# A change to a kernel

A Trainium2 kernel in Tile. Each change is traced through the code before it is run; then its result is given, and at the end why.

## The inputs

From the reference program:

~~~python
D_MODEL = 1024
BATCH = 1
SEQ = 256
DEPTH = 2
D_MIX = D_MODEL
CONV_CH = D_MIX // 2
SGU_CH = D_MIX - CONV_CH
CONV_GROUPS = 8
SGU_HEADS = 4
SGU_HEAD_DIM = SGU_CH // SGU_HEADS
CONV_WIDTH = 31
CHUNK = 128
D_IN = 2 * CONV_CH + 2 * SGU_CH
D_FF = 2816
N_EXPERTS = 8
TOP_K = 2
N_DENSE = (DEPTH + 1) // 2
N_MOE = DEPTH // 2
EPS = 1e-6
kernel_name = "hybrid_conv_gmlp_moe_block"
_drawn_inputs = setup_inputs
def setup_inputs(seed: int = 0) -> dict:
    key = jax.random.key(seed)
    ks = jax.random.split(key, 24)
    nrm = lambda k, shp, s: jax.random.normal(k, shp, jnp.float32) * s
    L = DEPTH
    return {
        "x": nrm(ks[0], (BATCH, SEQ, D_MODEL), 1.0),
        "norm_mix": 1.0 + nrm(ks[1], (L, D_MODEL), 0.05),
        "w_in": nrm(ks[2], (L, D_MODEL, D_IN), D_MODEL ** -0.5),
        "conv_w": nrm(ks[3], (L, CONV_WIDTH, 1, CONV_CH), CONV_WIDTH ** -0.5),
        "conv_b": nrm(ks[4], (L, CONV_CH), 0.02),
        "conv_ng": 1.0 + nrm(ks[5], (L, CONV_CH), 0.05),
        "conv_nb": nrm(ks[6], (L, CONV_CH), 0.02),
        "sgu_ng": 1.0 + nrm(ks[7], (L, SGU_CH), 0.05),
        "sgu_nb": nrm(ks[8], (L, SGU_CH), 0.02),
        "sgu_w": nrm(ks[9], (L, SGU_HEADS, CHUNK, CHUNK), CHUNK ** -0.5),
        "sgu_b": 1.0 + nrm(ks[10], (L, SGU_HEADS, CHUNK), 0.1),
        "w_out": nrm(ks[11], (L, D_MIX, D_MODEL), D_MIX ** -0.5),
        "norm_ffn": 1.0 + nrm(ks[12], (L, D_MODEL), 0.05),
        "ffn_wg": nrm(ks[13], (N_DENSE, D_MODEL, D_FF), D_MODEL ** -0.5),
        "ffn_wu": nrm(ks[14], (N_DENSE, D_MODEL, D_FF), D_MODEL ** -0.5),
        "ffn_wd": nrm(ks[15], (N_DENSE, D_FF, D_MODEL), D_FF ** -0.5),
        "moe_router": nrm(ks[16], (N_MOE, D_MODEL, N_EXPERTS), D_MODEL ** -0.5),
        "moe_wg": nrm(ks[17], (N_MOE, N_EXPERTS, D_MODEL, D_FF), D_MODEL ** -0.5),
        "moe_wu": nrm(ks[18], (N_MOE, N_EXPERTS, D_MODEL, D_FF), D_MODEL ** -0.5),
        "moe_wd": nrm(ks[19], (N_MOE, N_EXPERTS, D_FF, D_MODEL), D_FF ** -0.5),
        "norm_final": 1.0 + nrm(ks[20], (D_MODEL,), 0.05),
    }
def setup_inputs(seed=0):
    import zlib
    import numpy as np
    out = dict(_drawn_inputs(seed))
    spreads = {}
    factors = {'conv_nb': 3.632, 'sgu_nb': 3.929}
    for name, (base, spread) in spreads.items():
        noise = np.random.default_rng([zlib.crc32(name.encode()), seed]).standard_normal(out[name].shape)
        drawn = base * np.exp(spread * noise) if base else spread * noise
        out[name] = __import__('jax').numpy.asarray(drawn.astype(out[name].dtype))
    for name, factor in factors.items():
        out[name] = (out[name] * factor).astype(out[name].dtype)
    return out
~~~

## The kernel

This version passes the check below. Parts that the changes do not touch are left out, as marked.

~~~python
from contextlib import ExitStack
import concourse.bass as bass
import concourse.tile as tile
from concourse import mybir
from concourse._compat import with_exitstack
F32 = mybir.dt.float32
F32R = mybir.dt.float32r
I32 = mybir.dt.int32
AF = mybir.ActivationFunctionType
OP = mybir.AluOpType
AX = mybir.AxisListType
PSUM = bass.MemoryType.PSUM
P = 128
S = 256
NT = 2
D = 1024
KD = D // P
C = 512
NC4 = C // P
W = 31
PAD = W - 1
FF = 2816
KF = FF // P
E = 8
EPS = 1e-6
CHUNKS = [(0, 512), (512, 512), (1024, 512), (1536, 512), (2048, 512), (2560, 256)]
# ... lines 27 to 39 stand in the diff
    tc: tile.TileContext,
    x, norm_mix, w_in, conv_w, conv_b, conv_ng, conv_nb, sgu_ng, sgu_nb, sgu_w, sgu_b,
    w_out, norm_ffn, ffn_wg, ffn_wu, ffn_wd, moe_router, moe_wg, moe_wu, moe_wd, norm_final,
    out,
):
    nc = tc.nc
    V = nc.vector
    A = nc.scalar
    G = nc.gpsimd
    T = nc.tensor
    consts = ctx.enter_context(tc.tile_pool(name="consts", bufs=1))
    rawp = ctx.enter_context(tc.tile_pool(name="raw", bufs=RAW_BUFS))
    splitp = ctx.enter_context(tc.tile_pool(name="split", bufs=SPLIT_BUFS))
    mmp = ctx.enter_context(tc.tile_pool(name="mm", bufs=6, space=PSUM))
# ... lines 54 to 61 stand in the diff
        return trp.tile([P, 512], F32, name=name, tag="tr")
    units = []
    def col_units(w, c0, n, native=()):
        wv = w.rearrange("(k p) f -> p k f", p=P)
        per = 2048 // n
        ids = []
        for k0 in range(0, KD, per):
# ... lines 69 to 72 left out
    def row_units(w, k0, k1, native=False):
        wv = w.rearrange("(k p) f -> p k f", p=P)
        ids = []
# ... lines 76 to 80 left out
    plan = {}
    for l in range(2):
        for hf in range(2):
            plan[l, "gate", hf] = col_units(w_in[l], 512 + hf * 256, 256, NATIVE[l][f"gate{hf}"])
            plan[l, "a", hf] = col_units(w_in[l], hf * 256, 256, NATIVE[l][f"a{hf}"])
        for nm, c0 in (("v", 1536), ("u", 1024)):
# ... lines 87 to 89 left out
        if l == 0:
            for ci, (c0, n) in enumerate(CHUNKS):
                plan["fg", ci] = col_units(ffn_wg[0], c0, n)
                plan["fu", ci] = col_units(ffn_wu[0], c0, n)
            plan["fd"] = row_units(ffn_wd[0], 0, KF)
    for e in range(E):
        for ci, (c0, n) in enumerate(CHUNKS):
# ... lines 97 to 124 stand in the diff
        return ready.pop(i)
    bulk, side = [], []
    pace = dict(left=0.0, hold=0)
    def pop():
        if side and (pace["hold"] <= 0 or not bulk):
            cost, fn, pace["hold"] = side.pop(0)
        else:
            cost, fn = bulk.pop(0)
            pace["hold"] -= 1
        pace["left"] -= cost
        fn()
    def step(us):
        pace["left"] += us
        while (bulk or side) and pace["left"] > 0:
            pop()
        if not (bulk or side):
            pace["left"] = min(pace["left"], 0.0)
    done = set()
    def mark(name):
        return (0.0, lambda: done.add(name), 0)
    def need(name):
        while name not in done:
            pop()
        done.discard(name)
    def spend(us):
        pace["left"] -= us
    def flush():
        while bulk or side:
            pop()
        pace["left"] = 0.0
    def passes(bank, n, w, lo, xs_, c, t, first, last):
        sl = slice(t * P, (t + 1) * P)
        if lo is None:
            T.matmul(bank, xs_[2][:, c, sl], w, start=first, stop=last)
        else:
            T.matmul(bank, xs_[0][:, c, sl], w, start=first, stop=False)
            T.matmul(bank, xs_[0][:, c, sl], lo, start=False, stop=False)
            T.matmul(bank, xs_[1][:, c, sl], w, start=False, stop=last)
    def proj(ids, n, xs_, banks, mid=None):
        k = 0
        for j, i in enumerate(ids):
            hi, lo = unit(i)
            for q in range((2048 if lo is None else 1024) // n):
                for t, b in enumerate(banks):
                    ws = slice(q * n, (q + 1) * n)
                    passes(b[:, :n], n, hi[:, ws], None if lo is None else lo[:, ws], xs_, k, t, k == 0, k == KD - 1)
                k += 1
                step(len(banks) * n * (4 if lo is None else 3) / 2400)
            if mid is not None and j in mid:
                mid[j]()
    def down(ids, k0, as_, banks, first, last, mid=None, tail=0):
        k = k0
        nh = len(ids) - tail
        held = []
# ... lines 179 to 214 left out
    ident = consts.tile([P, P], F32, name="ident")
# ... lines 216 to 218 left out
    trim = consts.tile([P, P], F32, name="trim")
# ... lines 220 to 224 left out
    blk = consts.tile([P, P], F32, name="blk")
# ... lines 226 to 228 left out
    cen = consts.tile([P, P], F32, name="cen")
# ... lines 230 to 240 left out
    vt = consts.tile([P, 64], F32, name="vt")
    cwt = consts.tile([P, 2, W * NC4], F32, name="cwt")
    ps = tr_tile()
# ... lines 244 to 251 left out
    nc.scalar.dma_start(gfin, bass.AP(tensor=norm_final.tensor, offset=norm_final.offset, ap=[[0, P], [1, D]]))
    iot = consts.tile([P, P], F32, name="iot")
    gffn = consts.tile([P, D], F32, name="gffn")
    nc.scalar.dma_start(gffn, bass.AP(tensor=norm_ffn.tensor, offset=norm_ffn.offset + D, ap=[[0, P], [1, D]]))
# ... lines 256 to 266 left out
    smallp = ctx.enter_context(tc.tile_pool(name="small", bufs=2))
    def rsqrt_ops(o, v, n):
# ... lines 269 to 276 left out
        ops = [init, guess]
# ... lines 278 to 286 left out
    xp = tc.alloc_tile_pool(name="xt", bufs=1, side="right")
    class Stage:
        def __init__(self, g0, full, split=True):
            self.g0, self.full, self.split = g0, full, split
        def begin(self):
            self.xh = xp.tile([P, KD, S], F32R, name="xh") if self.split else None
            self.xl = xp.tile([P, KD, S], F32R, name="xl") if self.split else None
# ... lines 294 to 302 stand in the diff
                ps = transpose_pair(xs, k2)
                src += [(2 * k2 + q, ps[:, q * S:(q + 1) * S]) for q in range(2)]
            if self.split:
                for k, ps in src:
                    A.activation(self.xh[:, k], ps, AF.Copy, scale=vt[:, self.g0 + k:self.g0 + k + 1])
                for k, ps in src:
                    V.scalar_tensor_tensor(self.xl[:, k], ps, vt[:, self.g0 + k:self.g0 + k + 1], self.xh[:, k].bitcast(F32),
                                           op0=OP.mult, op1=OP.subtract)
                spend(1.6)
            if self.full:
                for k, ps in src:
                    g = vt[:, self.g0 + k:self.g0 + k + 1]
                    if dve:
                        V.tensor_scalar(self.xf[:, k], ps, g, None, op0=OP.mult)
                    else:
                        A.activation(self.xf[:, k], ps, AF.Copy, scale=g)
        def squares(self, h, pool):
            for t in range(NT):
# ... lines 321 to 327 stand in the diff
        def rstd(self):
            for op in self.rstd_ops():
                op()
        def second(self, pool):
            self.quad(1)
            self.squares(1, pool)
            self.pace_rstd()
        def pace_rstd(self):
            side.extend((0.2, op, 0) for op in self.rstd_ops())
            side.append(mark("r"))
    def transpose_pair(src, k2):
        ps = tr_tile()
        for q in range(2):
            for t in range(NT):
                T.transpose(ps[:, q * S + t * P:q * S + (t + 1) * P], src[:, t, (2 * k2 + q) * P:(2 * k2 + q + 1) * P], ident)
        return ps
    def residual(bk, h):
        for t in range(NT):
            sl = slice(h * 512, (h + 1) * 512)
            V.tensor_tensor(xs[:, t, sl], xs[:, t, sl], bk[t][h], op=OP.add)
    def handover(bk, nxt, pool):
        def right():
            residual(bk, 1)
            nxt.squares(0, pool)
        return dict(left=lambda: residual(bk, 0), half=lambda: nxt.quad(0), right=right)
    def split_ps(h, l, ps):
        A.activation(h, ps, AF.Copy)
        V.tensor_sub(l, ps, h.bitcast(F32))
# ... lines 356 to 362 stand in the diff
            cpad = pool.tile([P, NC4, PAD + S], F32, name="cpad")
            G.memset(cpad[:, :, :PAD], 0.0)
            sig = pool.tile([P, NT, C], F32, name="sig")
            cg = pool.tile([P, NT, C], F32, name="cg")
            u = pool.tile([P, NT, C], F32, name="u")
            v = pool.tile([P, NT, C], F32, name="v")
# ... lines 369 to 543 stand in the diff
            A.activation(sg[:, :n], pg[:, :n], AF.Silu)
            V.tensor_tensor(sg[:, :n], sg[:, :n], pu[:, :n], op=OP.mult)
        else:
            A.activation(sg[:, :n], pg[:, :n], AF.Silu, scale=g_scale)
            V.scalar_tensor_tensor(sg[:, :n], pu[:, :n], g_scale, sg[:, :n], op0=OP.mult, op1=OP.mult)
        return sg
    def dense(sg, nxt):
        with ExitStack() as c2:
            pool = c2.enter_context(tc.tile_pool(name="ffn", bufs=1))
            xt, r = sg.t, sg.r
            ah = pool.tile([P, KF, S], F32R, name="ah")
            al = pool.tile([P, KF, S], F32R, name="al")
            def transposes(ci, sgs):
                c0, n = CHUNKS[ci]
                for j2 in range(n // 256):
                    ps = tr_tile()
                    for q in range(2):
                        for t in range(NT):
                            o = j2 * 256 + q * P
                            T.transpose(ps[:, q * S + t * P:q * S + (t + 1) * P], sgs[t][:, o:o + P], ident)
                    k = c0 // P + j2 * 2
                    split_ps(ah[:, k:k + 2], al[:, k:k + 2], ps.rearrange("p (c s) -> p c s", c=2))
# ... lines 566 to 574 stand in the diff
                proj(plan["fu", ci], n, xt, pu)
                pend = (ci, [act_unit(pool, n, pg[t], pu[t], r[:, t:t + 1], "sg") for t in range(NT)])
            bk = [[mm_tile("pd") for _ in range(2)] for _ in range(NT)]
            ids = plan["fd"]
            down(ids[:4], 0, (ah, al), bk, True, False)
            transposes(*pend)
            down(ids[4:], 4, (ah, al), bk, False, True, handover(bk, nxt, pool), 4)
    def moe(sg):
        with ExitStack() as c2:
# ... lines 584 to 588 left out
            gate = pool.tile([P, NT, E], F32, name="gate")
# ... lines 590 to 595 left out
            g12 = pool.tile([P, 2, NT], F32, name="g12")
            cmax = pool.tile([P, 1], F32, name="cmax")
            rank = pool.tile([P, NT, E], F32, name="rank")
            sel = pool.tile([P, NT, E], F32, name="sel")
            lg = pool.tile([P, NT, E], F32, name="lg")
# ... lines 601 to 607 stand in the diff
                for t in range(NT):
                    V.tensor_tensor(xg_[:, t, cs], xs[:, t, cs], gffn[:, cs], op=OP.mult)
            sg.rstd()
            pl = tr_tile("plog")
            for t in range(NT):
                for k in range(KD):
# ... lines 614 to 768 left out
            def finish(t):
                ms = smallp.tile([P, 2], F32, name="fms")
                va = smallp.tile([P, 2], F32, name="fva")
                rf = smallp.tile([P, 1], F32, name="frs")
                for h2 in range(2):
                    sl = slice(h2 * 512, (h2 + 1) * 512)
                    sq = pool.tile([P, 512], F32, name="fsq", tag="msg", bufs=4)
# ... lines 776 to 779 left out
                for h2 in range(2):
                    sl = slice(h2 * 512, (h2 + 1) * 512)
                    V.scalar_tensor_tensor(xs[:, t, sl], xs[:, t, sl], rf, gfin[:, sl], op0=OP.mult, op1=OP.mult)
                    nc.sync.dma_start(ov[:, t, sl], xs[:, t, sl])
            for t in range(NT):
                finish(t)
# ... lines 786 to 800 stand in the diff
        dense(stages[1], stages[2])
    with manual(MANUAL[3]):
        mixer(1, stages[2], stages[3])
    with manual(MANUAL[4]):
        moe(stages[3])
_INS = ["x", "norm_mix", "w_in", "conv_w", "conv_b", "conv_ng", "conv_nb", "sgu_ng", "sgu_nb", "sgu_w", "sgu_b",
        "w_out", "norm_ffn", "ffn_wg", "ffn_wu", "ffn_wd", "moe_router", "moe_wg", "moe_wu", "moe_wd", "norm_final"]
_OUTS = [((1, S, D), "float32")]
def kernel(**inputs):
# ... lines 810 to 814 left out
    for name in _INS:
        a = _np.ascontiguousarray(inputs[name])
        arrays[f"in_{name}_dram"] = a
        args.append(nc.dram_tensor(f"in_{name}_dram", a.shape, mybir.dt.from_np(a.dtype), kind="ExternalInput").ap())
    for i, (shape, dtype) in enumerate(_OUTS):
        args.append(nc.dram_tensor(f"out_{i}_dram", shape, mybir.dt.from_np(_np.dtype(dtype)), kind="ExternalOutput").ap())
# ... lines 821 to 824 left out
~~~

## The check

Each version is built for the chip and then run in the instruction-level simulator with its race detector on. The run must end, and the outputs must be finite and agree with the reference within bounds. A version can fail by a data race, a semaphore race, a deadlock, NaN or inf, wrong values, a read of memory that it has not written, or a refusal by the build. The simulator fills memory that was never written with NaN and refuses most reads of bytes that still belong to an earlier tile. Tile gives a tile its slot at its first write; tiles of one tag take their slots in the order in which the code first writes them, while other ready work may be reordered; a deadlock over slots is found when the kernel is built. The race detector takes semaphore waits and drains, with what follows from them, as order. Queue order serves between TensorE's matmuls and transposes, except in the row-tile case below; on another engine it does not order a compute instruction's write after an earlier compute instruction's read, whatever the distance. It also counts as data races, when nothing orders them, two engines on one PSUM bank and 32-partition quadrant, reads included; two matmuls from different row tiles of one tiling mode into one bank and quadrant; and two Pool instructions in which different Q7 cores both read or both write the same 16 partitions, the cores being counted from each operand's start partition. A wait on an engine's compute instruction covers its earlier compute instructions. Most reads of SBUF or PSUM bytes last written under another tensor's name are refused, padding included.

## Change 1, to the kernel above

~~~diff
--- before.py
+++ after.py
@@ -27,13 +27,79 @@
 RAW_BUFS = 8
 SPLIT_BUFS = 5
 AHEAD = 3
-MANUAL = (0,0,0,0,0)
+MANUAL = (1, 1, 1, 1, 1)
 NATIVE = (
     dict(gate0=(), a0=(), gate1=(), a1=(), v=(0, 1, 2, 3), u=(0, 1, 2, 3)),
     dict(gate0=(), a0=(), gate1=(), a1=(), v=(0, 1, 2, 3), u=(0, 1, 2, 3)),
 )
 PE_TAPS = (2, 2, 2, 4)
-SGU_LAG = 2.0
+OC_FIRST = True
+class Schedule:
+    DELAY = dict(PE=0.2, DVE=0.13, ACT=0.2, SP=2.0)
+    TABLE = 1.28
+    def __init__(self):
+        self.ops, self.writer, self.readers = [], {}, {}
+    def add(self, eng, cost, fn, r=(), w=(), table=None, delay=None):
+        i = len(self.ops)
+        deps = set()
+        for b in r:
+            if b in self.writer:
+                deps.add(self.writer[b])
+        for b in w:
+            if b in self.writer:
+                deps.add(self.writer[b])
+            deps.update(self.readers.get(b, ()))
+        for b in r:
+            self.readers.setdefault(b, []).append(i)
+        for b in w:
+            self.writer[b] = i
+            self.readers[b] = []
+        deps.discard(i)
+        self.ops.append((eng, cost, fn, sorted(deps), table, self.DELAY[eng] if delay is None else delay))
+    def run(self, table=None):
+        n = len(self.ops)
+        users = [[] for _ in range(n)]
+        left = [len(o[3]) for o in self.ops]
+        for i, o in enumerate(self.ops):
+            for d in o[3]:
+                users[d].append(i)
+        path = [0.0] * n
+        for i in range(n - 1, -1, -1):
+            o = self.ops[i]
+            path[i] = o[1] + max((path[j] + (o[5] if self.ops[j][0] != o[0] or o[0] == "DVE" else 0.0) for j in users[i]), default=0.0)
+        clock = dict(PE=0.0, DVE=0.0, ACT=0.0, SP=0.0)
+        at = [0.0] * n
+        ready = {e: [] for e in clock}
+        for i in range(n):
+            if not left[i]:
+                ready[self.ops[i][0]].append(i)
+        for _ in range(n):
+            best = None
+            for e, q in ready.items():
+                if not q:
+                    continue
+                start = {}
+                for i in q:
+                    load = self.TABLE if e == "ACT" and self.ops[i][4] not in (None, table) else 0.0
+                    start[i] = max(clock[e], at[i]) + load
+                soon = min(start.values()) + 0.05
+                i = max((i for i in q if start[i] <= soon), key=lambda i: (path[i], -i))
+                if best is None or start[i] < best[0]:
+                    best = (start[i], e, i)
+            t0, e, i = best
+            eng, cost, fn, deps, tb, delay = self.ops[i]
+            ready[e].remove(i)
+            if tb is not None and e == "ACT":
+                table = tb
+            clock[e] = t0 + cost
+            fn()
+            for j in users[i]:
+                same = self.ops[j][0] == e and e != "DVE"
+                at[j] = max(at[j], t0 + cost + (0.0 if same else delay))
+                left[j] -= 1
+                if not left[j]:
+                    ready[self.ops[j][0]].append(j)
+        self.total = max(clock.values())
 @with_exitstack
 def hybrid_trunk(
     ctx: ExitStack,
@@ -54,8 +120,6 @@
     trp = ctx.enter_context(tc.tile_pool(name="tr", bufs=2, space=PSUM))
     xs = consts.tile([P, NT, D], F32, name="xs")
     xv = x[0].rearrange("(t p) d -> p t d", p=P)
-    for h in range(2):
-        nc.sync.dma_start(xs[:, :, h * 512:(h + 1) * 512], xv[:, :, h * 512:(h + 1) * 512])
     def mm_tile(name):
         return mmp.tile([P, 512], F32, name=name, tag="mm")
     def tr_tile(name="ptr"):
@@ -97,28 +161,39 @@
             plan["mg", e, ci] = col_units(moe_wg[0, e], c0, n)
             plan["mu", e, ci] = col_units(moe_wu[0, e], c0, n)
         plan["md", e] = row_units(moe_wd[0, e], 0, KF)
-    st = dict(next=0, raw=None)
-    ready = {}
+    st = dict(next=0, nraw=0, nsplit=0)
+    ready, rawof = {}, {}
+    def load_raw(i):
+        ap, h, n = units[i]
+        rawof[i] = rawp.tile([P, 2048], F32, name="wraw")
+        if h == 0:
+            rawof[i + 1] = rawof[i]
+        dst = rawof[i].rearrange("p (k f) -> p k f", f=n)
+        m = 2048 // n
+        cut = m // 2 if i == 0 else m
+        for q in range(0, m, cut):
+            nc.sync.dma_start(dst[:, q:q + cut], ap[:, q:q + cut])
+        if h == 2:
+            ready[i] = (rawof[i], None)
+    def split_hi(i):
+        h = units[i][1]
+        ready[i] = [splitp.tile([P, 1024], F32R, name="whi"), None]
+        A.activation(ready[i][0], rawof[i][:, h * 1024:(h + 1) * 1024], AF.Copy)
+    def split_lo(i):
+        h = units[i][1]
+        ready[i][1] = splitp.tile([P, 1024], F32R, name="wlo")
+        V.tensor_sub(ready[i][1], rawof[i][:, h * 1024:(h + 1) * 1024], ready[i][0].bitcast(F32))
     def unit_next():
         i = st["next"]
         st["next"] += 1
-        ap, h, n = units[i]
+        h = units[i][1]
         if h != 1:
-            st["raw"] = rawp.tile([P, 2048], F32, name="wraw")
-            dst = st["raw"].rearrange("p (k f) -> p k f", f=n)
-            m = 2048 // n
-            for q in (range(0, m, m // 2) if i == 0 else (0,)):
-                z = q + m // 2 if i == 0 else m
-                nc.sync.dma_start(dst[:, q:z], ap[:, q:z])
-        if h == 2:
-            ready[i] = (st["raw"], None)
-            return
-        src = st["raw"][:, h * 1024:(h + 1) * 1024]
-        hi = splitp.tile([P, 1024], F32R, name="whi")
-        lo = splitp.tile([P, 1024], F32R, name="wlo")
-        A.activation(hi, src, AF.Copy)
-        V.tensor_sub(lo, src, hi.bitcast(F32))
-        ready[i] = (hi, lo)
+            st["nraw"] += 1
+            load_raw(i)
+        if h != 2:
+            st["nsplit"] += 1
+            split_hi(i)
+            split_lo(i)
     def unit(i):
         while st["next"] <= min(i + AHEAD, len(units) - 1):
             unit_next()
@@ -294,9 +369,10 @@
             self.xf = xp.tile([P, KD, S], F32, name="xf") if self.full else None
             self.ms = smallp.tile([P, NT, 2], F32, name="ms")
             self.r = smallp.tile([P, NT], F32, name="rstd")
+            self.va = smallp.tile([P, 2, NT], F32, name="rms_v")
             self.t = (self.xh, self.xl, self.xf)
-        def quad(self, h, dve=False):
-            if h == 0:
+        def quad(self, h, dve=False, begin=True):
+            if h == 0 and begin:
                 self.begin()
             src = []
             for k2 in (2 * h, 2 * h + 1):
@@ -321,7 +397,7 @@
                 sq = pool.tile([P, 512], F32, name="sq_scr", bufs=1)
                 A.activation(sq, xs[:, t, h * 512:(h + 1) * 512], AF.Square, accum_out=self.ms[:, t, h:h + 1])
         def rstd_ops(self):
-            va = smallp.tile([P, 2, NT], F32, name="rms_v")
+            va = self.va
             return [lambda: V.tensor_scalar(va[:, 0], self.ms[:, :, 0], 1.0 / D, EPS, op0=OP.mult, op1=OP.add),
                     lambda: V.scalar_tensor_tensor(va[:, 1], self.ms[:, :, 1], 1.0 / D, va[:, 0], op0=OP.mult, op1=OP.add),
                     ] + rsqrt_ops(self.r, va[:, 1], NT)
@@ -356,7 +432,9 @@
     def mixer(l, sg, nxt):
         with ExitStack() as c2:
             pool = c2.enter_context(tc.tile_pool(name=f"mix{l}", bufs=1))
-            xt, r = sg.t, sg.r
+            xt, r = (sg.t, sg.r) if l else (None, None)
+            S_ = Schedule()
+            add = S_.add
             sgb = pool.tile([P, 2, C], F32, name="sgb")
             wst = pool.tile([P, 4, P], F32, name="wst")
             swr = pool.tile([P, 4, P], F32, name="swr")
@@ -369,175 +447,284 @@
             acc = pool.tile([P, NC4, S], F32, name="acc")
             xc = pool.tile([P, NC4, S], F32, name="xc")
             y = pool.tile([P, KD, S], F32, name="y")
-            def taps(c):
-                def tap(w):
-                    wv = cwt[:, l, w * NC4 + c:w * NC4 + c + 1]
-                    src = cpad[:, c, w:w + S]
-                    if w == 0:
-                        V.tensor_scalar(acc[:, c], src, wv, vt[:, 32 + 4 * l + c:33 + 4 * l + c], op0=OP.mult, op1=OP.add)
-                    else:
-                        V.scalar_tensor_tensor(acc[:, c], src, wv, acc[:, c], op0=OP.mult, op1=OP.add)
-                return [(0.4, lambda w=w: tap(w)) for w in range(W - PE_TAPS[c])]
-            late = []
-            chains = {}
-            def pe_conv(cs, ps):
-                for c, o in cs:
-                    m = PE_TAPS[c]
-                    for w in range(W - m, W):
-                        dg = pool.tile([P, P], F32, name="dg", bufs=4)
-                        A.activation(dg, cen, AF.Copy, scale=cwt[:, l, w * NC4 + c:w * NC4 + c + 1])
-                        T.matmul(ps[:, o:o + S], dg, cpad[:, c, w:w + S], start=(w == W - m), stop=False)
-                    T.matmul(ps[:, o:o + S], cen, acc[:, c], start=(m == 0), stop=True)
-            def conv_norm(c0, m, silu_late=False):
-                n = 4 * m
-                hold = {}
-                sqc = pool.tile([P, 2, S], F32, name="sqc")
-                va = smallp.tile([P, 8], F32, name="cvar")
-                rs = smallp.tile([P, 8], F32, name="crs")
-                rb = pool.tile([P, 8, 64], F32, name="crb")
-                def centre():
-                    ps = tr_tile("pcen")
-                    pe_conv([(c0 + q, q * S) for q in range(m)], ps)
-                    pv = ps[:, :m * S].rearrange("p (c s) -> p c s", c=m)
-                    A.activation(sqc[:, :m], pv, AF.Square)
-                    A.activation(xc[:, c0:c0 + m], pv, AF.Copy)
-                def variance():
-                    ps = hold["pv"] = tr_tile("pvar")
-                    for q in range(m):
+            sqc = [pool.tile([P, S], F32, name=f"sqc{i}") for i in range(2)]
+            crb = [pool.tile([P, 4, 64], F32, name=f"crb{i}") for i in range(2)]
+            dgs = [pool.tile([P, P], F32, name=f"dg{i}") for i in range(4)]
+            va4 = pool.tile([P, NC4, 4], F32, name="va4")
+            rs4 = pool.tile([P, NC4, 4], F32, name="rs4")
+            st6 = pool.tile([P, 8, 6], F32, name="st6")
+            mv = pool.tile([P, 8, 2], F32, name="mv")
+            va = pool.tile([P, 8], F32, name="vva")
+            rv = pool.tile([P, 8], F32, name="rv")
+            nb = pool.tile([P, 8], F32, name="nb")
+            newt = {}
+            for nm, n in (("r", NT), ("v", 8), (0, 4), (1, 4), (2, 4), (3, 4)):
+                for q, dt in (("t", I32), ("y", F32), ("z", F32)):
+                    newt[nm, q] = pool.tile([P, n], dt, name=f"nw_{nm}_{q}")
+            mm = [mm_tile(f"mm{i}") for i in range(6)]
+            tr = [tr_tile(f"tr{i}") for i in range(2)]
+            count = dict(tr=0, dg=0)
+            def new_tr():
+                i = count["tr"] % 2
+                count["tr"] += 1
+                return tr[i], ("tr", i)
+            held = {}
+            nsp0, nraw0 = st["nsplit"], st["nraw"]
+            back_ = st["next"]
+            ns, nr = st["nsplit"], st["nraw"]
+            for j in range(st["next"] - 1, -1, -1):
+                if j not in ready:
+                    break
+                if units[j][1] != 2:
+                    ns -= 1
+                    held[j] = (("hi", ns % SPLIT_BUFS), ("lo", ns % SPLIT_BUFS))
+            def want(i):
+                while st["next"] <= i:
+                    j = st["next"]
+                    st["next"] += 1
+                    h = units[j][1]
+                    if h != 1:
+                        st["nraw"] += 1
+                        add("SP", 2.91, lambda j=j: load_raw(j), w=(("raw", (st["nraw"] - 1) % RAW_BUFS), "loads"))
+                    rb = ("raw", (st["nraw"] - 1) % RAW_BUFS)
+                    if h == 2:
+                        held[j] = (rb,)
+                        continue
+                    q = st["nsplit"] % SPLIT_BUFS
+                    st["nsplit"] += 1
+                    add("ACT", 0.95, lambda j=j: split_hi(j), r=(rb,), w=(("hi", q), "his"))
+                    add("DVE", 1.14, lambda j=j: split_lo(j), r=(rb, ("hi", q)), w=(("lo", q), "los"))
+                    held[j] = (("hi", q), ("lo", q))
+            def e_proj(ids, n, bk, k_after=None):
+                k = 0
+                for j, i in enumerate(ids):
+                    want(i)
+                    native = units[i][1] == 2
+                    per = (2048 if native else 1024) // n
+                    for q in range(per):
+                        def f(i=i, q=q, k=k, native=native):
+                            hi, lo = ready[i]
+                            ws = slice(q * n, (q + 1) * n)
+                            for t in range(NT):
+                                passes(mm[bk[t]][:, :n], n, hi[:, ws], None if native else lo[:, ws], xt, k, t, k == 0, k == KD - 1)
+                        add("PE", NT * n * (4 if native else 3) / 2400 + 0.02, f,
+                            r=held[i] + ((("xf", k),) if native else (("xh", k), ("xl", k))), w=[("mm", bk[t]) for t in range(NT)])
+                        k += 1
+            def e_transposes(src, names, k2, cost=0.44):
+                ps, nm = new_tr()
+                def f():
+                    for q in range(2):
                         for t in range(NT):
-                            o = q * 4 + t * 2
-                            T.matmul(ps[:, o:o + 2], sqc[:, q, t * P:(t + 1) * P], blk[:, 0:128:64], start=True, stop=True)
-                def spread():
-                    A.activation(rb[:, :n], rs[:, :n, None].to_broadcast([P, n, 64]), AF.Copy)
-                def back_():
-                    ps = hold["pb"] = tr_tile("prb")
-                    for q in range(m):
-                        for t in range(NT):
-                            o = q * 4 + t * 2
-                            T.transpose(ps[:, q * S + t * P:q * S + (t + 1) * P], rb[:, o:o + 2], ident)
-                def scale_():
-                    V.tensor_tensor(xc[:, c0:c0 + m], xc[:, c0:c0 + m],
-                                    hold["pb"][:, :m * S].rearrange("p (c s) -> p c s", c=m), op=OP.mult)
-                    for c in range(c0, c0 + m):
-                        i = 4 * l + c
-                        fn = lambda c=c, i=i: A.activation(y[:, c], xc[:, c], AF.Silu, scale=vt[:, 40 + i:41 + i],
-                                                           bias=vt[:, 48 + i:49 + i])
-                        if silu_late and not chains.get("u"):
-                            late.append(fn)
+                            T.transpose(ps[:, q * S + t * P:q * S + (t + 1) * P],
+                                        src[:, t, (2 * k2 + q) * P:(2 * k2 + q + 1) * P], ident)
+                add("PE", cost, f, r=names, w=(nm,))
+                return ps, nm
+            def e_quad(stg, h):
+                sp, full = stg.split, stg.full
+                for k2 in (2 * h, 2 * h + 1):
+                    ps, nm = e_transposes(xs, [("xs", t, h) for t in range(NT)], k2)
+                    for q in range(2):
+                        k = 2 * k2 + q
+                        src = ps[:, q * S:(q + 1) * S]
+                        g = vt[:, stg.g0 + k:stg.g0 + k + 1]
+                        if sp:
+                            add("ACT", 0.36, lambda k=k, src=src, g=g: A.activation(stg.xh[:, k], src, AF.Copy, scale=g),
+                                r=(nm,), w=(("xh", k),))
+                            add("DVE", 0.40, lambda k=k, src=src, g=g: V.scalar_tensor_tensor(
+                                stg.xl[:, k], src, g, stg.xh[:, k].bitcast(F32), op0=OP.mult, op1=OP.subtract),
+                                r=(nm, ("xh", k)), w=(("xl", k),))
+                        if full:
+                            add("ACT", 0.36, lambda k=k, src=src, g=g: A.activation(stg.xf[:, k], src, AF.Copy, scale=g),
+                                r=(nm,), w=(("xf", k),))
+            def e_squares(stg, h):
+                for t in range(NT):
+                    sq = sqc2[t]
+                    add("ACT", 0.62, lambda t=t, sq=sq: A.activation(
+                        sq, xs[:, t, h * 512:(h + 1) * 512], AF.Square, accum_out=stg.ms[:, t, h:h + 1]),
+                        r=(("xs", t, h),), w=(("sq", t), ("ms", t, h)), delay=0.35)
+            def e_newton(nm, o, vv, n, r_, w_):
+                tt, yy, zz = (newt[nm, q] for q in "tyz")
+                b = (("nw", nm),)
+                add("DVE", 0.075, lambda: V.tensor_scalar(tt, vv.bitcast(I32), 1, None, op0=OP.logical_shift_right), r=r_, w=b)
+                add("DVE", 0.075, lambda: V.tensor_scalar(yy.bitcast(I32), tt, -1.0, float(0x5F3759DF), op0=OP.mult, op1=OP.add), w=b)
+                for i in range(3):
+                    dst = o if i == 2 else yy
+                    add("DVE", 0.075, lambda: V.tensor_tensor(zz, yy, yy, op=OP.mult), w=b)
+                    add("DVE", 0.075, lambda: V.scalar_tensor_tensor(zz, zz, -0.5, vv, op0=OP.mult, op1=OP.mult), w=b)
+                    add("DVE", 0.075, lambda dst=dst: V.scalar_tensor_tensor(dst, zz, 1.5, yy, op0=OP.add, op1=OP.mult),
+                        w=b + (w_ if i == 2 else ()))
+            def e_rstd(stg):
+                va2 = stg.va
+                add("DVE", 0.075, lambda: V.tensor_scalar(va2[:, 0], stg.ms[:, :, 0], 1.0 / D, EPS, op0=OP.mult, op1=OP.add),
+                    r=(("ms", 0, 0), ("ms", 1, 0)), w=("va2",))
+                add("DVE", 0.075, lambda: V.scalar_tensor_tensor(va2[:, 1], stg.ms[:, :, 1], 1.0 / D, va2[:, 0],
+                                                                 op0=OP.mult, op1=OP.add),
+                    r=(("ms", 0, 1), ("ms", 1, 1)), w=("va2",))
+                e_newton("r", stg.r, va2[:, 1], NT, ("va2",), ("rstd",))
+            sqc2 = [pool.tile([P, 512], F32, name=f"sq_{i}") for i in range(2)]
+            if l == 0:
+                sg.begin()
+                xt = sg.t
+                r = sg.r
+                for h in range(2):
+                    add("SP", 1.46, lambda h=h: nc.sync.dma_start(xs[:, :, h * 512:(h + 1) * 512], xv[:, :, h * 512:(h + 1) * 512]),
+                        w=[("xs", t, h) for t in range(NT)] + ["loads"])
+                e_quad(sg, 0)
+                e_squares(sg, 0)
+            e_quad(sg, 1)
+            e_squares(sg, 1)
+            e_rstd(sg)
+            add("ACT", 0.1, lambda: nc.scalar.dma_start(swr, sgu_w[l].rearrange("h t s -> t h s")), w=("swr",), delay=4.0)
+            for i, g in enumerate((sgu_ng, sgu_nb)):
+                add("ACT", 0.1, lambda i=i, g=g: nc.scalar.dma_start(
+                    sgb[:, i], bass.AP(tensor=g.tensor, offset=g.offset + l * C, ap=[[0, P], [1, C]])), w=(("sgb", i),), delay=4.0)
+            for hf in range(2):
+                cs = slice(hf * 256, (hf + 1) * 256)
+                gb, ab = ((0, 1), (2, 3)) if hf == 0 else ((4, 5), (0, 1))
+                e_proj(plan[l, "gate", hf], 256, gb)
+                for t in range(NT):
+                    add("ACT", 0.36, lambda t=t, cs=cs, gb=gb: A.activation(sig[:, t, cs], mm[gb[t]][:, :256], AF.Sigmoid,
+                                                                          scale=r[:, t:t + 1]),
+                        r=(("mm", gb[t]), "rstd"), w=(("sig", hf, t),), table="sigmoid")
+                e_proj(plan[l, "a", hf], 256, ab)
+                for t in range(NT):
+                    add("DVE", 0.33, lambda t=t, cs=cs, ab=ab: V.scalar_tensor_tensor(
+                        cg[:, t, cs], mm[ab[t]][:, :256], r[:, t:t + 1], sig[:, t, cs], op0=OP.mult, op1=OP.mult),
+                        r=(("mm", ab[t]), ("sig", hf, t), "rstd"), w=(("cg", hf, t),))
+                ps, nm = e_transposes(cg, [("cg", hf, t) for t in range(NT)], hf)
+                add("ACT", 0.48, lambda ps=ps, hf=hf: A.activation(
+                    cpad[:, 2 * hf:2 * hf + 2, PAD:], ps.rearrange("p (c s) -> p c s", c=2), AF.Copy),
+                    r=(nm,), w=(("cpad", 2 * hf), ("cpad", 2 * hf + 1)))
+            e_proj(plan[l, "v"], 512, (2, 3))
+            for t in range(NT):
+                add("ACT", 0.57, lambda t=t: A.activation(v[:, t], mm[2 + t], AF.Gelu, scale=r[:, t:t + 1]),
+                    r=(("mm", 2 + t), "rstd"), w=[("v", t, h) for h in range(4)], table="gelu")
+            def e_conv(c):
+                m = PE_TAPS[c]
+                i = 4 * l + c
+                for w in range(W - m):
+                    def f(w=w):
+                        wv = cwt[:, l, w * NC4 + c:w * NC4 + c + 1]
+                        src = cpad[:, c, w:w + S]
+                        if w == 0:
+                            V.tensor_scalar(acc[:, c], src, wv, vt[:, 32 + i:33 + i], op0=OP.mult, op1=OP.add)
                         else:
-                            fn()
-                items = [(0.0, centre, 5), (0.0, variance, 2)]
-                items.append((0.08, lambda: V.tensor_scalar(va[:, :n], hold["pv"][:, :n], EPS, None, op0=OP.add), 1))
-                items += [(0.08, op, 1) for op in rsqrt_ops(rs[:, :n], va[:, :n], n)]
-                items += [(0.0, spread, 3), (0.0, back_, 2), (0.4 * m, scale_, 1)]
-                return items
-            def glu(hf):
-                cs = slice(hf * 256, (hf + 1) * 256)
-                bk = [mm_tile("zg") for _ in range(NT)]
-                mid = {}
-                if hf == 0:
-                    if l:
-                        mid[0] = lambda: sg.second(pool)
-                else:
-                    mid[0] = lambda: to_channels(0)
-                proj(plan[l, "gate", hf], 256, xt, bk, mid)
-                if hf == 0:
-                    need("r")
-                for t in range(NT):
-                    A.activation(sig[:, t, cs], bk[t][:, :256], AF.Sigmoid, scale=r[:, t:t + 1])
-                bk = [mm_tile("za") for _ in range(NT)]
-                proj(plan[l, "a", hf], 256, xt, bk)
-                for t in range(NT):
-                    V.scalar_tensor_tensor(cg[:, t, cs], bk[t][:, :256], r[:, t:t + 1], sig[:, t, cs], op0=OP.mult, op1=OP.mult)
-                spend(1.0)
-            def to_channels(hf):
-                ps = transpose_pair(cg, hf)
-                A.activation(cpad[:, 2 * hf:2 * hf + 2, PAD:], ps.rearrange("p (c s) -> p c s", c=2), AF.Copy)
-                if hf == 0:
-                    a0, a1 = taps(0), taps(1)
-                    m = max(len(a0), len(a1))
-                    for w in range(m):
-                        bulk.extend(a0[w:w + 1] + a1[w:w + 1])
-                    bulk.append((0.0, lambda: side.extend(conv_norm(0, 2, True))))
-                    bulk.extend(taps(2))
-                    bulk.append((0.0, lambda: side.extend(conv_norm(2, 1))))
-                    bulk.extend(taps(3))
-            glu(0)
-            glu(1)
-            def side_loads():
-                nc.scalar.dma_start(swr, sgu_w[l].rearrange("h t s -> t h s"))
-                for i, g in enumerate((sgu_ng, sgu_nb)):
-                    nc.scalar.dma_start(sgb[:, i], bass.AP(tensor=g.tensor, offset=g.offset + l * C, ap=[[0, P], [1, C]]))
-            bk = [mm_tile("zv") for _ in range(NT)]
-            mid = {0: lambda: (to_channels(1), side_loads())}
-            proj(plan[l, "v"], 512, xt, bk, mid)
+                            V.scalar_tensor_tensor(acc[:, c], src, wv, acc[:, c], op0=OP.mult, op1=OP.add)
+                    add("DVE", 0.396, f, r=(("cpad", c),), w=(("acc", c),))
+                b = c % 2 if c < 2 else c
+                pc = mm[b][:, :S]
+                for w in range(W - m, W):
+                    dg = count["dg"] % 4
+                    count["dg"] += 1
+                    add("ACT", 0.3, lambda w=w, dg=dg: A.activation(dgs[dg], cen, AF.Copy, scale=cwt[:, l, w * NC4 + c:w * NC4 + c + 1]),
+                        w=(("dg", dg),))
+                    add("PE", 0.44, lambda w=w, dg=dg: T.matmul(pc, dgs[dg], cpad[:, c, w:w + S], start=(w == W - m), stop=False),
+                        r=(("dg", dg), ("cpad", c)), w=(("mm", b),))
+                add("PE", 0.44, lambda: T.matmul(pc, cen, acc[:, c], start=(m == 0), stop=True), r=(("acc", c),), w=(("mm", b),))
+                sq = sqc[c % 2]
+                add("ACT", 0.27, lambda: A.activation(sq, pc, AF.Square), r=(("mm", b),), w=(("sqc", c % 2),))
+                add("ACT", 0.27, lambda: A.activation(xc[:, c], pc, AF.Copy), r=(("mm", b),), w=(("xc", c),))
+                ps, nm = new_tr()
+                def var():
+                    for t in range(NT):
+                        T.matmul(ps[:, t * 2:t * 2 + 2], sq[:, t * P:(t + 1) * P], blk[:, 0:128:64], start=True, stop=True)
+                add("PE", 0.4, var, r=(("sqc", c % 2),), w=(nm,))
+                add("DVE", 0.075, lambda: V.tensor_scalar(va4[:, c], ps[:, :4], EPS, None, op0=OP.add), r=(nm,), w=(("va4", c),))
+                e_newton(c, rs4[:, c], va4[:, c], 4, (("va4", c),), (("rs4", c),))
+                rb = crb[c % 2]
+                add("ACT", 0.31, lambda: A.activation(rb, rs4[:, c, :, None].to_broadcast([P, 4, 64]), AF.Copy),
+                    r=(("rs4", c),), w=(("crb", c % 2),))
+                ps2, nm2 = new_tr()
+                def tb():
+                    for t in range(NT):
+                        T.transpose(ps2[:, t * P:(t + 1) * P], rb[:, t * 2:t * 2 + 2], ident)
+                add("PE", 0.22, tb, r=(("crb", c % 2),), w=(nm2,))
+                add("DVE", 0.335, lambda: V.tensor_tensor(xc[:, c], xc[:, c], ps2[:, :S], op=OP.mult), r=(nm2,), w=(("xc", c),))
+                add("ACT", 0.4, lambda: A.activation(y[:, c], xc[:, c], AF.Silu, scale=vt[:, 40 + i:41 + i], bias=vt[:, 48 + i:49 + i]),
+                    r=(("xc", c),), w=(("y", c),), table="silu")
+            e_conv(0)
+            e_conv(1)
+            e_proj(plan[l, "u"], 512, (4, 5))
             for t in range(NT):
-                A.activation(v[:, t], bk[t], AF.Gelu, scale=r[:, t:t + 1])
-            st6 = smallp.tile([P, 8, 6], F32, name="st6")
-            mv = smallp.tile([P, 8, 2], F32, name="mv")
-            va = smallp.tile([P, 8], F32, name="vva")
-            rv = smallp.tile([P, 8], F32, name="rv")
-            nb = smallp.tile([P, 8], F32, name="nb")
-            def stats(i):
-                t, h = divmod(i, 4)
-                V.bn_stats(st6[:, i], v[:, t, h * P:(h + 1) * P])
-            def centre_v():
-                V.scalar_tensor_tensor(nb, mv[:, :, 0], -1.0, rv, op0=OP.mult, op1=OP.mult)
-                for i in range(8):
-                    t, h = divmod(i, 4)
-                    A.activation(v[:, t, h * P:(h + 1) * P], v[:, t, h * P:(h + 1) * P], AF.Identity,
-                                 scale=rv[:, i:i + 1], bias=nb[:, i:i + 1])
-            items = [(0.2, lambda i=i: stats(i), 0) for i in range(8)]
-            items += [(0.08, lambda i=i: V.bn_aggr(mv[:, i], st6[:, i]), 0) for i in range(8)]
-            items.append((0.08, lambda: V.tensor_scalar(va, mv[:, :, 1], EPS, None, op0=OP.add), 1))
-            items += [(0.08, op, 1) for op in rsqrt_ops(rv, va, 8)]
-            items.append((0.08, centre_v, 6))
-            for i in range(2):
-                items.append((1.14, lambda i=i: V.tensor_tensor(v, v, sgb[:, i, None, :].to_broadcast([P, NT, C]),
-                                                                op=(OP.mult, OP.add)[i]), 1))
-            side.extend([(0.0, lambda: None, 4)] + items + [mark("v")])
-            def mask_w():
-                ps = tr_tile()
+                add("ACT", 0.57, lambda t=t: A.activation(u[:, t], mm[4 + t], AF.Gelu, scale=r[:, t:t + 1]),
+                    r=(("mm", 4 + t), "rstd"), w=[("u", t, h) for h in range(4)], table="gelu")
+            ps, nm = new_tr()
+            def tw(ps=ps):
                 for h in range(4):
                     T.transpose(ps[:, h * P:(h + 1) * P], swr[:, h], ident)
-                V.tensor_tensor(wst, ps.rearrange("p (h t) -> p h t", h=4),
-                                trim[:, None, :].to_broadcast([P, 4, P]), op=OP.mult)
-                spend(0.7)
-            bk = [mm_tile("zu") for _ in range(NT)]
-            proj(plan[l, "u"], 512, xt, bk, {0: mask_w})
+            add("PE", 0.44, tw, r=("swr",), w=(nm,))
+            add("DVE", 0.6, lambda ps=ps: V.tensor_tensor(wst, ps.rearrange("p (h t) -> p h t", h=4),
+                                                          trim[:, None, :].to_broadcast([P, 4, P]), op=OP.mult), r=(nm,), w=("wst",))
+            for i in range(8):
+                t, h = divmod(i, 4)
+                add("DVE", 0.2, lambda i=i, t=t, h=h: V.bn_stats(st6[:, i], v[:, t, h * P:(h + 1) * P]), r=(("v", t, h),), w=(("st6", i),))
+                add("DVE", 0.075, lambda i=i: V.bn_aggr(mv[:, i], st6[:, i]), r=(("st6", i),), w=(("mv", i),))
+            add("DVE", 0.075, lambda: V.tensor_scalar(va, mv[:, :, 1], EPS, None, op0=OP.add),
+                r=[("mv", i) for i in range(8)], w=("vva",))
+            e_newton("v", rv, va, 8, ("vva",), ("rv",))
+            add("DVE", 0.075, lambda: V.scalar_tensor_tensor(nb, mv[:, :, 0], -1.0, rv, op0=OP.mult, op1=OP.mult), r=("rv",), w=("nb",))
+            for i in range(8):
+                t, h = divmod(i, 4)
+                add("ACT", 0.39, lambda i=i, t=t, h=h: A.activation(
+                    v[:, t, h * P:(h + 1) * P], v[:, t, h * P:(h + 1) * P], AF.Identity, scale=rv[:, i:i + 1], bias=nb[:, i:i + 1]),
+                    r=("nb", "rv"), w=(("v", t, h),))
             for t in range(NT):
-                A.activation(u[:, t], bk[t], AF.Gelu, scale=r[:, t:t + 1])
-            need("v")
-            sps = []
+                for i in range(2):
+                    add("DVE", 0.6, lambda i=i, t=t: V.tensor_tensor(v[:, t], v[:, t], sgb[:, i], op=(OP.mult, OP.add)[i]),
+                        r=(("sgb", i),), w=[("v", t, h) for h in range(4)])
             for t in range(NT):
-                sp = mm_tile("sp")
-                sps.append(sp)
+                sp = mm[2 + t]
+                def fs(t=t, sp=sp):
+                    for h in range(4):
+                        T.matmul(sp[:, h * P:(h + 1) * P], wst[:, h], v[:, t, h * P:(h + 1) * P], start=True, stop=True)
+                add("PE", 0.88, fs, r=["wst"] + [("v", t, h) for h in range(4)], w=(("mm", 2 + t),))
                 for h in range(4):
-                    T.matmul(sp[:, h * P:(h + 1) * P], wst[:, h], v[:, t, h * P:(h + 1) * P], start=True, stop=True)
-            def gating(t, h):
-                sl = slice(h * P, (h + 1) * P)
-                V.scalar_tensor_tensor(u[:, t, sl], sps[t][:, sl], vt[:, 56 + 4 * l + h:57 + 4 * l + h], u[:, t, sl],
-                                       op0=OP.add, op1=OP.mult)
-            side[0:0] = [(0.27, lambda t=t, h=h: gating(t, h), 0) for t in range(NT) for h in range(4)] + [mark("u")]
-            pace["hold"] = 3
-            chains["u"] = True
-            while late:
-                late.pop(0)()
-            step(SGU_LAG)
-            need("u")
+                    sl = slice(h * P, (h + 1) * P)
+                    add("DVE", 0.265, lambda t=t, h=h, sl=sl, sp=sp: V.scalar_tensor_tensor(
+                        u[:, t, sl], sp[:, sl], vt[:, 56 + 4 * l + h:57 + 4 * l + h], u[:, t, sl], op0=OP.add, op1=OP.mult),
+                        r=(("mm", 2 + t),), w=(("u", t, h),))
             for c2_ in range(2):
-                ps = transpose_pair(u, c2_)
-                A.activation(y[:, 4 + c2_ * 2:6 + c2_ * 2], ps.rearrange("p (c s) -> p c s", c=2), AF.Copy)
-            bk = [[mm_tile("wo") for _ in range(2)] for _ in range(NT)]
-            down(plan[l, "og"], 4, (None, None, y), bk, True, False)
-            oc = plan[l, "oc"]
-            flush()
-            ch = conv_norm(3, 1)
-            ch[0][1]()
-            down(oc[:1], 0, (None, None, y), bk, False, False)
-            for it in ch[1:]:
-                it[1]()
-            down(oc[1:], 2, (None, None, y), bk, False, True, handover(bk, nxt, pool), 1)
+                ps, nm = e_transposes(u, [("u", t, h) for t in range(NT) for h in (2 * c2_, 2 * c2_ + 1)], c2_)
+                add("ACT", 0.48, lambda ps=ps, c2_=c2_: A.activation(
+                    y[:, 4 + c2_ * 2:6 + c2_ * 2], ps.rearrange("p (c s) -> p c s", c=2), AF.Copy),
+                    r=(nm,), w=(("y", 4 + 2 * c2_), ("y", 5 + 2 * c2_)))
+            ob = ((0, 1), (4, 5))
+            started = set()
+            def e_out(i, k0, last):
+                want(i)
+                parts = [(q, t, hs) for q in range(2) for t in range(NT) for hs in ((0, 1),)]
+                if last:
+                    parts = [(q, t, (h,)) for h in range(2) for q in range(2) for t in range(NT)]
+                for q, t, hs in parts:
+                    first = [h for h in hs if (t, h) not in started]
+                    started.update((t, h) for h in first)
+                    k = k0 + q
+                    def f(i=i, q=q, t=t, hs=hs, first=bool(first), k=k):
+                        w = ready[i][0]
+                        for h in hs:
+                            o = q * D + h * 512
+                            T.matmul(mm[ob[t][h]], y[:, k, t * P:(t + 1) * P], w[:, o:o + 512], start=first, stop=last and q == 1)
+                    add("PE", 0.86 * len(hs), f, r=held[i] + (("y", k),), w=[("mm", ob[t][h]) for h in hs])
+            og, oc = plan[l, "og"], plan[l, "oc"]
+            order = [(oc[0], 0), (og[0], 4), (og[1], 6), (oc[1], 2)] if OC_FIRST else [(og[0], 4), (og[1], 6), (oc[0], 0), (oc[1], 2)]
+            for i in sorted(i for i, _ in order):
+                want(i)
+            e_conv(2)
+            e_conv(3)
+            for j, (i, k0) in enumerate(order):
+                e_out(i, k0, j == 3)
+            nxt.begin()
+            for h in range(2):
+                for t in range(NT):
+                    sl = slice(h * 512, (h + 1) * 512)
+                    add("DVE", 0.6, lambda t=t, h=h, sl=sl: V.tensor_tensor(xs[:, t, sl], xs[:, t, sl], mm[ob[t][h]], op=OP.add),
+                        r=(("mm", ob[t][h]),), w=(("xs", t, h),))
+                e_quad(nxt, h) if h == 0 or nxt.split else None
+                e_squares(nxt, h)
+            want(st["next"] + AHEAD - 1)
+            if nxt.split:
+                e_rstd(nxt)
+            S_.run()
     def act_unit(pool, n, pg, pu, g_scale, name):
         sg = pool.tile([P, 512], F32, name=name, tag="msg", bufs=4)
         if g_scale is None:
@@ -566,9 +753,7 @@
             pend = None
             for ci, (c0, n) in enumerate(CHUNKS):
                 pg = [mm_tile("pg") for _ in range(NT)]
-                proj(plan["fg", ci], n, xt, pg, {0: lambda: sg.second(pool)} if ci == 0 else None)
-                if ci == 0:
-                    need("r")
+                proj(plan["fg", ci], n, xt, pg)
                 if pend is not None:
                     transposes(*pend)
                 pu = [mm_tile("pu") for _ in range(NT)]
@@ -601,7 +786,6 @@
             pool = tc.alloc_tile_pool(name="route", bufs=1)
             ht, r = sg.xf, sg.r
             sg.quad(1, True)
-            sg.squares(1, pool)
             xg_ = pool.tile([P, NT, D], F32, name="xg_")
             for hf in range(2):
                 cs = slice(hf * 512, (hf + 1) * 512)
@@ -786,15 +970,6 @@
     def manual(on):
         return tc.manual_schedule() if on else ExitStack()
     stages = [Stage(0, True), Stage(16, False), Stage(8, True), Stage(24, True, False)]
-    with manual(MANUAL[0]), tc.tile_pool(name="start", bufs=1) as pool:
-        stages[0].quad(0)
-        unit_next()
-        stages[0].quad(1)
-        unit_next()
-        unit_next()
-        for h in range(2):
-            stages[0].squares(h, pool)
-        stages[0].pace_rstd()
     with manual(MANUAL[1]):
         mixer(0, stages[0], stages[1])
     with manual(MANUAL[2]):
~~~

### Trace

Step 1. The diff, hunk by hunk.
- `MANUAL` becomes all ones; `Schedule` is added.
- The xs DMA leaves the top of the program.
- `unit_next` is split into `load_raw`, `split_hi` and `split_lo`, with counters `nraw` and `nsplit` (pools raw 8, split 5).
- `Stage` gets `va` in `begin`, and `quad` gets a `begin` flag.
- `mixer` is rewritten as `add(...)` records, with 6 fixed mm banks, 2 tr banks and fixed scratch tiles.
- `dense` loses `sg.second` and `need("r")`. `moe` loses `sg.squares(1, pool)`. The "start" block goes.

Step 2. What `Schedule` guarantees. `run` calls each `fn()` once its listed deps have been called. Tile then sees that call order as program order and makes the semaphores from the real accesses. A missing key could therefore give a wrong value, a read of bytes not yet written, or a slot cycle. In `add`, a read depends on the last writer, and a write depends on the last writer and all readers since. Deps only point back, so the graph has no cycle and `best` is never None.

Step 3. Raw and split slots. In layer 0, unit 0 (h=0, n=256) has `nraw`=1, so raw slot 0, and `cut`=4, giving DMAs at 0 and 4 of m=8. Its split takes hi 0 and lo 0. Unit 1 (h=1) makes no load and `rawof[1]` is set by `rawof[i + 1] = rawof[i]`. Unit 5 takes hi 0 again: its writer depends on `split_lo(0)` and on the matmuls reading `held[0]`, which were added before `want(5)`. The keys "loads", "his" and "los" keep first writes of a tag in slot order. Native units hold `(rb,)`, and their matmuls read that key. Can the four output units be wanted before their readers exist and reuse one raw slot? There are only four, against eight slots, and the next `want` stands after `e_out`. Closed.

Step 4. Carry-over into layer 1. `unit` in `dense` keeps 3 units ahead, so the gate0 pair and the first a0 half are ready. The backward loop gives them `held` slots from `ns` = nsplit-1 down and stops at the first popped unit. None is native, so no `held` key is missing. The fourth unit (a0, h=1) reads `rawof`, set when its partner was loaded, and `(nraw-1)%8` is that raw slot.

Step 5. Stage 0. `sg.begin()` precedes `xt = sg.t`. The xs DMAs write `("xs", t, h)`, and `e_quad` and `e_squares` read these. No printed line before the mixer reads xs. Norm chain: `e_newton` puts every operation on `("nw", nm)`, so it is serial. Its later reads of `vv` are unregistered; is `vv` overwritten? `va4[:, c]` and `va` are written once per mixer, and `stg.va` is a different tile per stage. Algebra: z=y², z=-0.5·z·v, y=(z+1.5)·y, three times, which is the reciprocal square root. The late binding of `dst` is handled by its default argument.

Step 6. Banks. gate0 uses 0,1; a0 2,3; gate1 4,5; a1 0,1; v 2,3; u 4,5. Conv 0 and 1 write 0 and 1 after the readers of a1 (`cg`). The spatial matmuls write 2,3 after v's Gelu, and conv 2,3 follow the gating reads of 2,3. Output uses 0,1,4,5, after the conv reads (sqc, xc) and u's Gelu. In `e_out`, `started` gives start=True only to the first matmul of each bank, and write keys keep that order. With OC_FIRST this is oc[0], q=0; the final stop is oc[1], q=1. The y rows are 0,1, then 4,5, 6,7, and 2,3, matching `k0`. Each bank has one open group.

Step 7. tr banks alternate by `new_tr` at add time, and each use writes its key, so a reuse follows the earlier reader. In conv, `var` writes 4 columns, exactly what `ps[:, :4]` reads. The two `tb` transposes write 256 columns and `ps2[:, :S]` reads 256. `rb[:, t*2:t*2+2]` is 128 columns wide. dg: with PE_TAPS (2,2,2,4), ten uses over four tiles; the eighth and later wait on their matmul readers through `("dg", dg)`. The taps w=0..W-m-1 on VectorE and W-m..30 on TensorE cover all 31.

Step 8. SGU: `bn_stats` reads v, and the centring writes v, so it follows. `nb` reads mv after `rv`, which follows every `("mv", i)`. The sgb multiply and add are chained by write keys. The spatial matmuls read wst and v, and gating writes u after Gelu. sgb and swr come by DMA with the keys read later.

Step 9. Single-buffer xt tiles. `nxt.xh` shares the only slot with `sg.xh`, while the keys are per k. Could a write of k=0 come before an old read of k=7? The new write needs xs, hence the final output banks, which need all of y. y[0..3] needs gate and a complete, and y[4..7] needs u and v complete. All old reads are called earlier. Closed by `r=held[i] + (("y", k),)`.

Step 10. Removed blocks. Stage 1 gets both quads, both squares and rstd in mixer 0, so `dense` may use `sg.r`. Stage 2 gets quad 0 and squares 0 through `handover`, then `e_quad(sg, 1)`, squares and `e_rstd` in mixer 1. Stage 3 gets quad 0 and both squares in mixer 1; `moe` still calls `sg.quad(1, True)` and `sg.rstd()`. ms is fully written each time.

Step 11. Space. Printed per-partition bytes: raw 65536, split 40960, xt 24576, printed consts about 19680, new mixer 45536 + 2048·3 + about 1056 + 4096 = 56832. The sum is about 207584, against about 208 KiB. Small tiles and left-out constants must fit in about 5408. Growth over the old mixer is about 3.1 KB, less what leaves `small`. The total cannot be formed, so a narrow risk remains.

Step 12. Manual order in `dense`. In `proj`, unit i+3 takes the split slot of i-2, whose matmuls are already emitted, so there is no cycle. In `down(..., 4)`, `held` suggests up to four units kept live beside three ahead, with five slots. If the unit prefetch there asks for a slot held by a later matmul, fixed order could deadlock. The deciding lines 179 to 214 are left out, so this is not a finding. The `moe` middle is left out too.

Step 13. Weighing. The printed lines show no missing dependency, no unwritten read and no illegal operand. The riskiest new access is the reuse of the xt slot by `nxt`, closed by the dependence through y. The remaining risks are fixed order in `down` with tail 4 (deadlock) and SBUF space. The forecast is a pass.

Verdict before the run: it passes the check (chance of passing: 68 in 100).

### Result

The version passed the check.

## Why change 1 passed

A near version read memory that it had not written, or went out of bounds:

~~~text
RuntimeError: Attempt to read data for sbuf tensor rstd_140 (id: 26) accessed memory that's potentially conflicting with
  - rows_92 (line 309, id: 12)
~~~

From that version to this one:

~~~diff
--- before.py
+++ after.py
@@ -121,6 +121,4 @@
     xs = consts.tile([P, NT, D], F32, name="xs")
     xv = x[0].rearrange("(t p) d -> p t d", p=P)
-    for h in range(2):
-        nc.sync.dma_start(xs[:, :, h * 512:(h + 1) * 512], xv[:, :, h * 512:(h + 1) * 512])
     def mm_tile(name):
         return mmp.tile([P, 512], F32, name=name, tag="mm")
@@ -435,6 +433,5 @@
         with ExitStack() as c2:
             pool = c2.enter_context(tc.tile_pool(name=f"mix{l}", bufs=1))
-            xt, r = sg.t, sg.r
-            xh, xl, xf = xt
+            xt, r = (sg.t, sg.r) if l else (None, None)
             S_ = Schedule()
             add = S_.add
@@ -566,8 +563,16 @@
                 e_newton("r", stg.r, va2[:, 1], NT, ("va2",), ("rstd",))
             sqc2 = [pool.tile([P, 512], F32, name=f"sq_{i}") for i in range(2)]
-            if l:
-                e_quad(sg, 1)
-                e_squares(sg, 1)
-                e_rstd(sg)
+            if l == 0:
+                sg.begin()
+                xt = sg.t
+                r = sg.r
+                for h in range(2):
+                    add("SP", 1.46, lambda h=h: nc.sync.dma_start(xs[:, :, h * 512:(h + 1) * 512], xv[:, :, h * 512:(h + 1) * 512]),
+                        w=[("xs", t, h) for t in range(NT)] + ["loads"])
+                e_quad(sg, 0)
+                e_squares(sg, 0)
+            e_quad(sg, 1)
+            e_squares(sg, 1)
+            e_rstd(sg)
             add("ACT", 0.1, lambda: nc.scalar.dma_start(swr, sgu_w[l].rearrange("h t s -> t h s")), w=("swr",), delay=4.0)
             for i, g in enumerate((sgu_ng, sgu_nb)):
@@ -966,13 +971,4 @@
         return tc.manual_schedule() if on else ExitStack()
     stages = [Stage(0, True), Stage(16, False), Stage(8, True), Stage(24, True, False)]
-    with manual(MANUAL[0]), tc.tile_pool(name="start", bufs=1) as pool:
-        stages[0].quad(0)
-        unit_next()
-        stages[0].quad(1)
-        unit_next()
-        unit_next()
-        for h in range(2):
-            stages[0].squares(h, pool)
-        stages[0].pace_rstd()
     with manual(MANUAL[1]):
         mixer(0, stages[0], stages[1])
~~~

The easiest break is the layer-0 RMS factor `r`. The old order queued its operations with `stages[0].pace_rstd()` into `side`, and only `pop` calls them; the old mixer forced that with `need("r")`. The new mixer calls neither `step`, `need` nor `flush`, so nothing drains `side` there.

The near version kept the "start" block and ran `e_rstd(sg)` only under `if l:`. In layer 0 nothing wrote `rstd` before the mixer used it. Its slot still held bytes of `rows_92`, and the simulator refused the read of `rstd_140`. The message does not name the reading instruction; likely it is the `AF.Sigmoid` activation with `scale=r[:, t:t + 1]`.

This version deletes the block and calls `e_quad(sg, 1)`, `e_squares(sg, 1)` and `e_rstd(sg)` for both layers. The final Newton operation writes key `"rstd"`, and the sigmoid carries `r=(("mm", gb[t]), "rstd")`. `Schedule.run` therefore calls the writer first, and Tile derives the semaphores from that order. `dense` may drop its own `need("r")` because `if nxt.split: e_rstd(nxt)` runs in mixer 0.

The deciding rule, that the simulator refuses most reads of bytes that still belong to an earlier tile, comes from the message and the stated check; the missing writer comes from the code.

On a chip. No chip run of this version is shown, and a pass in the simulator leaves that open.

The trace in hindsight. The forecast was right. Steps 2, 5 and 10 decided it, though step 10 never listed the mixer's lost `need("r")` or the undrained `side` queue, the hazard the near version met.

Step 7 is false: "the eighth and later wait"; with four `dg` tiles, the fifth use and later wait. Step 11 is false: "printed consts about 19680"; with `iot` they come to 20192, so the sum is 208096 and about 4,700 bytes remain, not "about 5408".

Steps 11 and 12 left doubts resting on left-out lines; the pass settles both for this build: the tiles fit, and `down` with tail 4 does not deadlock.

To carry over. When a kernel moves from a deferred-work queue to an explicit scheduler, list every value whose writer was queued there and check that the new order calls that writer, for each layer, before the first read.
